# A change to a kernel

A Trainium2 kernel in raw Bass. Each change is traced through the code before it is run; then its result is given, and at the end why.

## The inputs

From the reference program:

~~~python
D_MODEL = 1024
BATCH = 1
SEQ = 512
DEPTH = 1
GRID_W = 64
CTX_LEN = 256
N_MIXERS = 4
N_MOD = 6
EPS = 1e-6
FFN_HIDDEN = -(-8 * D_MODEL // (3 * 256)) * 256
GLA_HEADS = 4
GLA_QK = D_MODEL // 2
GLA_VD = D_MODEL
GLA_DK = GLA_QK // GLA_HEADS
GLA_DV = GLA_VD // GLA_HEADS
GLA_RANK = 16
GLA_GATE_NORM = 16.0
GLA_CHUNK = 64
GLA_IN = 2 * GLA_QK + GLA_VD + D_MODEL + 2 * GLA_RANK
HY_SHORT = 3
HY_BANDS = 16
HY_EMB = 1 + 2 * HY_BANDS
HY_FILTER_DIM = 64
HY_DECAY_TARGET = 1e-2
HY_FAST_DECAY = 0.3
HY_SLOW_DECAY = 1.5
ML_HEADS = 4
ML_INNER = 2 * D_MODEL
ML_DH = ML_INNER // ML_HEADS
ML_BLOCK = 4
ML_NBLOCKS = ML_INNER // ML_BLOCK
ML_CONV = 3
ML_CHUNK = 64
S5_GROUP = 16
S5_GROUPS = D_MODEL // S5_GROUP
S5_STATE = 64
S5_DT_MIN = 1e-3
S5_DT_MAX = 1e-1
N_GLA = (DEPTH + 3) // N_MIXERS
N_HY = (DEPTH + 2) // N_MIXERS
N_ML = (DEPTH + 1) // N_MIXERS
N_S5 = DEPTH // N_MIXERS
MIX_WIDTH = D_MODEL
POOL_WIDTH = MIX_WIDTH // 2
POOL_WINDOWS = (2, 4, 8, 16)
RET_HEADS = 4
def setup_inputs(seed=0):
    out = dict(first_inputs(seed))
    for name, value in second_inputs(seed + 1).items():
        if name != "x":
            out[name + "_2"] = value
    return out
def setup_inputs(seed=0):
    import zlib
    import numpy as np
    out = dict(_drawn_inputs(seed))
    spreads = {}
    factors = {'gla_norm_g': 5.065,
     'ffn1_norm_2': 3.046,
     'pool_scale_2': 2.761,
     'ret_norm_2': 4.333,
     'ffn2_norm_2': 3.824}
    for name, (base, spread) in spreads.items():
        noise = np.random.default_rng([zlib.crc32(name.encode()), seed]).standard_normal(out[name].shape)
        drawn = base * np.exp(spread * noise) if base else spread * noise
        out[name] = jnp.asarray(drawn.astype(out[name].dtype))
    for name, factor in factors.items():
        out[name] = (out[name] * factor).astype(out[name].dtype)
    return out
~~~

## The kernel

This version passes the check below. Parts that the changes do not touch are left out, as marked.

~~~python
from contextlib import ExitStack, contextmanager
import numpy as np
import concourse.bass as bass
from concourse import mybir
ALU = mybir.AluOpType
ACT = mybir.ActivationFunctionType
F32 = mybir.dt.float32
F32R = mybir.dt.float32r
U32 = mybir.dt.uint32
P = 128
D = 1024
T = 512
TC = 256
KD = D // P
F = 2816
KF = F // P
UC = 256
CPU = UC // P
# ... lines 19 to 24 left out
NCH = T // CHUNK
GATE_NORM = 16.0
PAIRS = T // P
HR = 4
RCH = T // P
# ... lines 30 to 37 left out
    _n += _w
# ... lines 39 to 44 stand in the diff
    def expect(self, sem, more=1):
        self.n[sem] = self.n.get(sem, 0) + more
    def has(self, sem):
        return self.n.get(sem, 0) > 0
    def now(self, sem, back=0):
        value = self.n.get(sem, 0) - back
        assert value > 0, str(sem)
        if self.i is not None and self.per.get(sem, 0):
            value = self.i * self.per[sem] + value
        return value
    def next(self, sem, more=1):
        self.expect(sem, more)
        return self.now(sem)
    def upto(self, sem, value):
        self.n[sem] = max(value, self.n.get(sem, 0))
        return self.now(sem)
    @contextmanager
    def loop(self, turns, per):
        start = dict(self.n)
        with self.eng.Fori(0, turns) as i:
            self.i, self.per = i, per
            yield i
            self.i = None
        for sem, n in self.n.items():
            grown = n - start.get(sem, 0)
            assert grown == per.get(sem, 0), (str(sem), grown, per.get(sem, 0))
            self.n[sem] = start.get(sem, 0) + turns * grown
        self.per = {}
def build(nc, a):
    with ExitStack() as ctx:
        sems = {}
        def sem(name):
            if name not in sems:
                sems[name] = ctx.enter_context(nc.semaphore(name))
            return sems[name]
        top = [256]
        def place(name, shape, dtype=F32, at=None):
            size = int(np.prod(shape[1:])) * 4
            if at is None:
                at = top[0]
                top[0] += (size + 31) // 32 * 32
            assert at + size <= nc.sbuf_usable_end, (name, at, size)
            return nc.alloc_sbuf_tensor_at(name, shape, dtype, offset=at)
# ... lines 88 to 91 left out
        KB = 1024
        base = nc.sbuf_base
        top[0] = (base + 31) // 32 * 32
# ... lines 95 to 98 left out
        xT = place("xT", [P, KD, T])
        act_at = here(32 * KB)
        a_hi = place("a_hi", [P, KD, T], F32R, act_at)
        a_lo = place("a_lo", [P, KD, T], F32R, act_at + 16 * KB)
        y_ffn = place("y_ffn", [P, KD, T], F32, act_at)
        big = here(88 * KB)
        g_hi = place("g_hi", [P, KF, T], F32R, big)
# ... lines 106 to 135 left out
        vr = place("vr", [P, RCH, HR * P], F32, big + 48 * KB)
        gr = place("gr", [P, HR, T], F32, big + 56 * KB)
        trig = place("trig", [P, 2, T], F32, big + 64 * KB)
# ... lines 139 to 141 left out
        pool_u = [place(f"pool_u{s}", [P, T], F32, big + (77 + 2 * s) * KB) for s in range(4)]
# ... lines 143 to 146 left out
        tmp = [place(f"tmp{s}", [P, T]) for s in range(4)]
        col4 = place("col4", [P, 16])
        root4 = place("root4", [P, 16])
# ... lines 150 to 156 stand in the diff
        mod = place("mod", [P, 6 * KD, 2])
        gain = place("gain", [P, 5, KD])
        end16 = place("end16", [P, HG])
        sc = place("sc", [P, KD, 2])
# ... lines 161 to 168 stand in the diff
        raw_loaded = [sem(f"raw_loaded{s}") for s in range(2)]
        hi_done = [sem(f"weight_hi_done{s}") for s in range(2)]
        lo_done = [sem(f"weight_lo_done{s}") for s in range(2)]
# ... lines 172 to 178 left out
        mix_loaded, stored = sem("mix_constants_loaded"), sem("out_stored")
        const_set, silu_c_done, mods_done = sem("constants_set"), sem("silu_c_done"), sem("modulation_done")
        sq_streamed, sq_stream_used = sem("square_streamed"), sem("square_stream_used")
        var_done, root_done, diag_done = sem("mean_square_done"), sem("inverse_root_done"), sem("diagonal_done")
        y_squared, sum_step = sem("y_squared"), sem("square_sum_step")
        y_scaled, x_added = sem("y_scaled"), sem("x_added")
# ... lines 185 to 191 stand in the diff
        ctx_exp, ctx_key, ctx_tok = sem("context_exp_done"), sem("context_key_done"), sem("context_key_turned")
# ... lines 193 to 197 left out
        u_copied, pooled, mixed_hi, mixed_lo = sem("pool_input_copied"), sem("pooled_done"), sem("mixed_hi_done"), sem("mixed_lo_done")
        roped, ret_in, ret_scores = sem("rotated"), sem("retention_operand_done"), sem("retention_scores_done")
        ktok_done, r_state, v_copied = sem("key_turned"), sem("retention_state_done"), sem("v_copied")
        gate_silu, ret_sq = sem("gate_silu_done"), sem("retention_squared")
        sums_ready, roots_ready = sem("square_sums_ready"), sem("roots_spread")
        glr_ready, gates_ready = sem("low_rank_ready"), sem("gates_ready")
        ctx_keys_ready, ctx_state_ready = sem("context_keys_ready"), sem("context_state_ready")
# ... lines 205 to 211 stand in the diff
        half_summed, out_done = sem("half_pair_summed"), sem("out_chunk_done")
        def col(name, j=0, n=1):
            return cols[:, COLS[name] + j:COLS[name] + j + n]
        def flat(t):
            return t[:].rearrange("p a b -> p (a b)")
        def spread(ap, axis, shape):
            return ap.unsqueeze(axis).to_broadcast(shape)
# ... lines 219 to 224 left out
        def _(sp):
# ... lines 226 to 254 left out
            def ffn(w_in, w_out):
                both = {x[s]: 1 for x in (hi_done, lo_done) for s in range(2)}
                with cnt.loop(F // UC, both) as i:
                    for s in range(2):
                        load(s, w_in[bass.ds(i * 2 + s, 1)].rearrange("u p w -> p (u w)"))
                with cnt.loop(D // UC, {x: 2 for x in both}) as i:
                    for j, (k0, k1) in enumerate(OUT_PARTS):
                        src = w_out[bass.ds(i, 1), :, k0 * UC:k1 * UC].rearrange("u p w -> p (u w)")
                        load(j % 2, src, (k1 - k0) * UC)
            ffn(a["ffn0_in"], a["ffn0_out"])
            ffn(a["ffn1_in"], a["ffn1_out"])
# ... lines 266 to 272 stand in the diff
                load(n % 2, a["mix_out"][n])
            ffn(a["ffn2_in"], a["ffn2_out"])
            for m in range(KD):
                sp.wait_ge(out_done, m + 1)
# ... lines 277 to 279 left out
        def _(pool):
            cnt = Counts(pool)
            pool.wait_ge(const_set, 3)
# ... lines 283 to 290 stand in the diff
            filled = [False] * 8
# ... lines 292 to 295 left out
            def mm(out, lhs, rhs, first, last):
                return pe.matmul(out, lhs, rhs, start=first, stop=last, skip_group_check=True)
# ... lines 298 to 303 left out
            def mod_tile(j):
                pe.wait_ge(mod_loaded, cnt.next(mod_loaded, 16))
# ... lines 306 to 312 stand in the diff
                order = [(k, c) for k in range(KD) for c in range(CPU)] if by_chunk else \
                        [(k, c) for c in range(CPU) for k in range(KD)]
                for k, c in order:
                    if by_chunk is norm_lo and c == 0:
                        pe.wait_ge(norm_lo, cnt.next(norm_lo))
                    if by_chunk is mixed_lo and c == 0 and k >= KD - HR:
                        pe.wait_ge(mixed_lo, cnt.upto(mixed_lo, k + 1))
                    m = mm3(bank[banks[c]][:], weights(s, k, c), (acts[0][:, k], acts[1][:, k]), k == 0, k == KD - 1)
                    if k == KD - 1:
# ... lines 322 to 334 stand in the diff
                    ins = token_sums(b, 0, tmp[m % 2], n, m == 0, m == KD - 1)
                    ins.then_inc(sq_stream_used if m < KD - 1 else sums_ready, 1)
            def stats_summed(b):
                token_sums(b, 0, sq_sum, T, True, True).then_inc(sums_ready, 1)
                broadcast(b, T, tmp[3])
# ... lines 340 to 508 left out
            def double_norm():
                stats_summed(6)
                stats_streamed(5, T)
                broadcast(5, T, tmp[3])
            pe.wait_ge(sum_step, cnt.next(sum_step, KD))
            for b in range(4):
# ... lines 515 to 534 stand in the diff
                            if k1 == KF:
                                pe.wait_ge(gated, cnt.now(gated))
                            for c in range(CPU):
                                b = 4 + 2 * j + c
                                for k in range(k0, k1):
                                    m = mm3(bank[b][:], weights(s, k - k0, c), (g_hi[:, k], g_lo[:, k]), k == 0, k == KF - 1)
                                if k1 == KF:
# ... lines 542 to 565 stand in the diff
                    if n < 4:
# ... lines 567 to 573 stand in the diff
                pe.wait_ge(lo_done[n], cnt.next(lo_done[n]))
                pe.wait_ge(roped, cnt.upto(roped, CPU * (n + 3)))
# ... lines 576 to 622 left out
            def ret_stats_of(h):
                pe.wait_ge(ret_sq, cnt.next(ret_sq))
# ... lines 625 to 640 stand in the diff
                    ret_scores_of(h + 1)
                ret_stats_of(h - 1)
                ret_out_of(h)
                if h + 1 < HR:
                    ret_states_of(h + 1)
# ... lines 646 to 665 stand in the diff
            def split_hi(s):
                act.wait_ge(raw_loaded[s], cnt.next(raw_loaded[s], 16))
                nc.scalar.activation(flat(w_hi[s]), flat(w_raw[s]), ACT.Copy).then_inc(hi_done[s], 1)
            def stream_squares(src, n, summed=False):
                for m in range(KD):
                    if summed:
                        act.wait_ge(x_added, cnt.next(x_added))
                    if m >= 2:
                        act.wait_ge(sq_stream_used, cnt.next(sq_stream_used))
                    nc.scalar.activation(tmp[m % 2][:, 0:n], src[:, m], ACT.Square).then_inc(sq_streamed, 1)
                cnt.expect(sq_stream_used)
            def norm_his(dst, n, shift=None):
                for m in range(KD):
                    act.wait_ge(scaled, cnt.next(scaled))
                    if shift is None:
                        ins = nc.scalar.activation(dst[:, m], tmp[m % 2][:, 0:n], ACT.Copy)
                    else:
                        ins = nc.scalar.activation(dst[:, m], tmp[m % 2][:, 0:n], ACT.Identity, bias=shift(m))
                    ins.then_inc(norm_hi, 1)
            def copy_out(b, dst, s=None):
                act.wait_ge(ready[b], cnt.next(ready[b]))
                nc.scalar.activation(dst, bank[b][:], ACT.Copy).then_inc(s or free[b], 1)
# ... lines 688 to 800 left out
            for n in range(4):
                for c in range(CPU):
# ... lines 803 to 805 left out
                    if m >= 2:
                        act.wait_ge(sum_step, cnt.next(sum_step))
                    nc.scalar.activation(tmp[m % 2][:], bank[b][:], ACT.Square).then_inc(y_squared, 1)
                    nc.scalar.activation(y_gla[:, m], bank[b][:], ACT.Copy).then_inc(free[b], 1)
# ... lines 810 to 829 stand in the diff
                        act.wait_ge(unit_used[0], cnt.next(unit_used[0]))
                        split_hi(0)
                        act.wait_ge(unit_used[1], cnt.next(unit_used[1]))
                        split_hi(1)
                        if not (final and j == 1):
# ... lines 835 to 843 stand in the diff
                    out_body(True)
                else:
# ... lines 846 to 870 stand in the diff
                nc.scalar.activation(m_hi[:, g], bank[6][:], ACT.Copy, scale=col("pool_scale", g)).then_inc(mixed_hi, 1)
            def turned(h):
                act.wait_ge(ret_keys, cnt.next(ret_keys))
# ... lines 874 to 882 stand in the diff
                nc.scalar.activation(ret_sq_t[:], bank[h % 2][:], ACT.Square).then_inc(ret_sq, 1)
            def mixed_upper(h):
                act.wait_ge(scaled, cnt.next(scaled))
                nc.scalar.activation(m_hi[:, 4 + h], gr[:, h], ACT.Copy).then_inc(mixed_hi, 1)
# ... lines 887 to 896 left out
            mixed_upper(HR - 1)
            for n in range(4):
# ... lines 899 to 905 stand in the diff
            cnt = Counts(dve)
            V = nc.vector
            def split_lo(s):
                dve.wait_ge(hi_done[s], cnt.next(hi_done[s]))
                V.tensor_tensor(flat(w_lo[s]), flat(w_raw[s]), flat(w_hi[s]).bitcast(F32), ALU.subtract).then_inc(lo_done[s], 1)
            def mean_square(b, n, width):
                dve.wait_ge(sums_ready, cnt.next(sums_ready))
                V.tensor_scalar(col4[:, 0:n], bank[b][:, 0:n], 1.0 / width, EPS, ALU.mult, ALU.add).then_inc(var_done, 1)
            def diagonal(dst, n, c0=0):
                V.tensor_tensor(dst[:, 0:n * P].rearrange("p (t q) -> p t q", q=P), spread(ident[:], 1, [P, n, P]),
                                spread(root4[:, c0:c0 + n], 2, [P, n, P]), ALU.mult).then_inc(diag_done, 1)
            def stats(b, diag, n=PAIRS):
                mean_square(b, n, D)
                dve.wait_ge(root_done, cnt.next(root_done))
                diagonal(diag, n)
                dve.wait_ge(roots_ready, cnt.next(roots_ready))
# ... lines 922 to 1125 left out
            def double_norm(y, c, gains, shift=None):
                stats(6, tmp[3])
                for m in range(KD + 1):
                    if m < KD:
                        V.scalar_tensor_tensor(y[:, m], y[:, m], gain[:, c, m:m + 1], bank[6][:], ALU.mult, ALU.mult).then_inc(y_scaled, 1)
                        cnt.expect(y_scaled)
                    if m:
                        dve.wait_ge(y_scaled, cnt.now(y_scaled, 1 if m < KD else 0))
# ... lines 1134 to 1183 stand in the diff
                        V.tensor_tensor(hidden(g_lo, m0, c), tmp[2 + c][:], hidden(g_hi, m0, c).bitcast(F32), ALU.subtract).then_inc(gated, 1)
                        cnt.expect(gated)
                def out_body(i, final=False):
                    for j in range(2):
                        split_lo(1)
                        split_lo(0)
                        split_lo(1)
# ... lines 1191 to 1224 stand in the diff
                u = cur = pool_u[g]
                s, turn = 1, 0
# ... lines 1227 to 1237 left out
            def rotate(n):
                dst = kr if n < 4 else qr
                for c in range(CPU):
# ... lines 1241 to 1247 stand in the diff
                    V.tensor_tensor(t[64:128, :], b[0:64, :], trig[0:64, 1], ALU.mult)
                    V.tensor_tensor(dst[:, h], b[:], trig[:, 0], ALU.mult).then_inc(dve_step, 1)
# ... lines 1250 to 1260 stand in the diff
            rotate(3)
# ... lines 1262 to 1303 left out
            for g in range(4):
# ... lines 1305 to 1309 left out
                if g == 1:
# ... lines 1311 to 1321 stand in the diff
                if h + 1 < HR:
# ... lines 1323 to 1328 left out
            ret_norm(HR - 1)
# ... lines 1330 to 1341 stand in the diff
def _units(w):
    n = w.shape[1] // UC
# ... lines 1344 to 1363 left out
    trig = np.stack([np.concatenate([cos, cos]), np.concatenate([sin, -sin])], 1).astype(f)
# ... lines 1365 to 1390 left out
    mod = np.asarray(mod_w)[0]
# ... lines 1392 to 1429 left out
~~~

## The check

Each version is built for the chip and then run in the instruction-level simulator with its race detector on. The run must end, and the outputs must be finite and agree with the reference within bounds. A version can fail by a data race, a semaphore race, a deadlock, NaN or inf, wrong values, a read of memory that it has not written, or a refusal by the build. The simulator fills memory that was never written with NaN and refuses most reads of bytes that still belong to an earlier tile.

## Change 1, to the kernel above

~~~diff
--- before.py
+++ after.py
@@ -39,6 +39,7 @@
 NCOLS = _n
 GATE_ORDER = [d * HG + h for h in range(HG) for d in range(2)]
 ROOT_BANKS = (4, 5, 6, 3)
+LAG = 3
 class Counts:
     def __init__(self, eng):
         self.eng, self.n, self.i, self.per = eng, {}, None, {}
@@ -150,7 +151,7 @@
         power = place("power", [P, 16])
         dec_k = [[place(f"{x}0", [P, T]) for x in ("qd", "kd", "ke")],
                  [place(f"{x}1", [P, T], F32, big + (8 + 2 * j) * KB) for j, x in enumerate(("qd", "kd", "ke"))]]
-        sq_sum = dec_k[0][0]
+        sq_sum, sq_pool = dec_k[0][0], dec_k[0][2]
         ret_q, ret_k, ret_p = ([tmp[j], dec_k[0][i]] for i, j in enumerate((0, 1, 3)))
         ends = [place(f"ends{s}", [P, NCH]) for s in range(2)]
         cols = place("cols", [P, NCOLS])
@@ -161,8 +162,10 @@
         ident = place("ident", [P, P])
         ones = place("ones", [P, P])
         masks = place("masks", [P, 2, P])
+        reset_at = top[0]
         reset = place("reset", [P, T])
         one = place("one", [P, 1])
+        roots = place("roots", [P, T], F32, reset_at)
         bank = [ctx.enter_context(nc.psum_tensor(f"bank{b}", [P, T], F32)) for b in range(8)]
         ready = [sem(f"bank_ready{b}") for b in range(8)]
         free = [sem(f"bank_free{b}") for b in range(8)]
@@ -185,7 +188,10 @@
         scaled, norm_hi, norm_lo = sem("norm_scaled"), sem("norm_hi_done"), sem("norm_lo_done")
         silu_done, prod_done, gate_hi, gated = sem("silu_done"), sem("product_done"), sem("gated_hi_done"), sem("gated_done")
         chunk_done, sq_done = sem("chunk_done"), sem("chunk_squared")
-        pair_done = [sem(f"column_pair_done{j}") for j in range(2)]
+        pair_out = [sem(f"column_pair_out{j}") for j in range(2)]
+        gate_scaled, up_scaled = sem("gate_scaled"), sem("up_scaled")
+        roots_spread, roots_copied = sem("norm_roots_spread"), sem("norm_roots_copied")
+        pool_squared, gate_out = sem("pool_squared"), sem("retention_gate_scaled")
         rank_hi, rank_lo, glr_hi = sem("rank_hi_done"), sem("rank_lo_done"), sem("glr_hi_done")
         act_step, dve_step = sem("act_step"), sem("dve_step")
         abs_done, ln_done, log_gate, scanned = sem("abs_done"), sem("ln_done"), sem("log_gate_done"), sem("scan_done")
@@ -205,7 +211,7 @@
         scan_keys, scan_scores, kv_ready = sem("scan_keys_ready"), sem("scan_scores_ready"), sem("kv_ready")
         o_ready = sem("o_ready")
         silu_in, up_ready, out_ready = sem("ffn_gate_ready"), sem("ffn_up_ready"), sem("ffn_out_ready")
-        rope_ready, pool_mapped, mix_out = sem("rotation_input_ready"), sem("pool_mapped"), sem("mix_out_ready")
+        proj_ready, pool_mapped, mix_out = sem("projection_ready"), sem("pool_mapped"), sem("mix_out_ready")
         ret_keys, ret_scored, ret_kv, ret_o_ready = (sem("retention_keys_ready"), sem("retention_scores_ready"),
                                                      sem("retention_kv_ready"), sem("retention_out_ready"))
         log_min, ctx_end, ret_o = sem("log_gate_min_done"), sem("context_end_done"), sem("retention_out_gated")
@@ -266,7 +272,7 @@
             for n in range(10):
                 load(n % 2, a["mix_in"][n])
                 if n == 1:
-                    sp.wait_ge(chunk_done, 2 * KD)
+                    sp.wait_ge(pair_out[1], 6)
                     for dst, name in ((trig, "trig"), (decay, "decay"), (pool_w, "pool_w"), (pool_n, "pool_n")):
                         sp.dma_start(dst[:], a[name]).then_inc(mix_loaded, 16)
             for n in range(4):
@@ -283,8 +289,41 @@
             def inverse_root(n):
                 pool.wait_ge(var_done, cnt.next(var_done))
                 nc.gpsimd.tensor_tensor(root4[:, 0:n], col4[:, 0:n], power[:, 0:n], ALU.pow).then_inc(root_done, 1)
-            for n in (4, 2, 16, 4, 4, 4, 4, 4, 4, 4, 4, 4, 4, 4):
+            def add_squares(j, chunks):
+                for c in range(CPU):
+                    if c == 0:
+                        pool.wait_ge(chunk_done, cnt.next(chunk_done))
+                    else:
+                        pool.wait_ge(pair_out[j], cnt.next(pair_out[j]))
+                    pool.wait_ge(sum_step, cnt.now(sum_step))
+                    at = xT[:, chunks[c]]
+                    if len(at.shape) == 3:
+                        at = at.rearrange("p o t -> p (o t)")
+                    nc.gpsimd.tensor_tensor(sq_pool[:], at, at, ALU.mult).then_inc(pool_squared, 1)
+                    pool.wait_ge(pool_squared, cnt.next(pool_squared))
+                    nc.gpsimd.tensor_tensor(sq_sum[:], sq_sum[:], sq_pool[:], ALU.add).then_inc(sum_step, 1)
+                    cnt.expect(sum_step)
+            for n in (4, 2, 16, 4, 4):
                 inverse_root(n)
+            inverse_root(4)
+            for m in range(KD):
+                pool.wait_ge(y_scaled, KD + m + 1)
+                nc.gpsimd.tensor_tensor(xT[:, m], xT[:, m], y_ffn[:, m], ALU.add).then_inc(x_added, 1)
+            inverse_root(4)
+            cnt.expect(chunk_done, KD // 2)
+            cnt.expect(sum_step, 2 * KD)
+            for j in range(2):
+                cnt.expect(pair_out[j], 4)
+            with cnt.loop(2, {chunk_done: 2, pair_out[0]: 1, pair_out[1]: 1, sum_step: 4, pool_squared: 4}) as i:
+                for j in range(2):
+                    add_squares(j, [bass.ds(i * 4 + (2 * j + c), 1) for c in range(CPU)])
+            inverse_root(4)
+            for n in range(HR):
+                inverse_root(4)
+            for n in range(4):
+                add_squares(n % 2, (CPU * n, CPU * n + 1))
+            inverse_root(4)
+            inverse_root(4)
         @block.tensor
         def _(pe):
             cnt = Counts(pe)
@@ -306,7 +345,7 @@
                 for k in range(KD):
                     m = mm(bank[7][:, j:j + 1], mod_raw[:, k], sc[:, k, 0:1], k == 0, k == KD - 1)
                 m.then_inc(mod_used, 1)
-            def unit(s, banks, acts, by_chunk=None, says=None, tile=None):
+            def unit(s, banks, acts, by_chunk=None, says=None, tile=None, roots_to=None, streamed=False):
                 pe.wait_ge(lo_done[s], cnt.next(lo_done[s]))
                 for b in banks:
                     take(b)
@@ -322,13 +361,19 @@
                         m.then_inc(says or ready[banks[c]], 1)
                     if tile is not None and order.index((k, c)) == KD - 1:
                         mod_tile(tile)
+                    if roots_to is not None and order.index((k, c)) == KD - 1:
+                        broadcast(roots_to, T, tmp[3], roots_spread)
+                    if streamed and c == CPU - 1:
+                        pe.wait_ge(sq_streamed, cnt.next(sq_streamed))
+                        m = token_sums(5, 0, tmp[k % 2], T, k == 0, k == KD - 1)
+                        m.then_inc(sq_stream_used if k < KD - 1 else sums_ready, 1)
             def token_sums(b, col0, src, n, first, last):
                 for j in range(n // P):
                     m = mm(bank[b][:, col0 + j:col0 + j + 1], src[:, j * P:(j + 1) * P], ones[:, 0:1], first and j == 0, last)
                 return m
-            def broadcast(b, n, diag):
+            def broadcast(b, n, diag, says=roots_ready):
                 pe.wait_ge(diag_done, cnt.next(diag_done))
-                mm(bank[b][:, 0:n], ones[:], diag[:, 0:n], True, True).then_inc(roots_ready, 1)
+                mm(bank[b][:, 0:n], ones[:], diag[:, 0:n], True, True).then_inc(says, 1)
             def stats_streamed(b, n):
                 for m in range(KD):
                     pe.wait_ge(sq_streamed, cnt.next(sq_streamed))
@@ -515,20 +560,26 @@
                 take(b)
                 filled[b] = False
             double_norm()
-            def ffn(final=False):
-                def group(by_chunk=None):
-                    if cnt.has(silu_done):
-                        pe.wait_ge(silu_done, cnt.now(silu_done))
-                    unit(0, (0, 1), (a_hi, a_lo), by_chunk, silu_in)
-                    cnt.expect(silu_done, CPU)
-                    if cnt.has(gated):
-                        pe.wait_ge(gated, cnt.now(gated))
-                    unit(1, (2, 3), (a_hi, a_lo), None, up_ready)
-                    cnt.expect(gated, CPU)
+            def ffn(scaled=True, streamed=False, final=False):
+                gate_free, up_free = (gate_scaled, up_scaled) if scaled else (silu_done, gated)
+                def group(first=False):
+                    if cnt.has(gate_free):
+                        pe.wait_ge(gate_free, cnt.now(gate_free))
+                    unit(0, (0, 1), (a_hi, a_lo), norm_lo if first else None, silu_in, streamed=first and streamed)
+                    cnt.expect(gate_free, CPU)
+                    if first and scaled and not streamed:
+                        pe.wait_ge(sum_step, cnt.next(sum_step, KD))
+                        token_sums(5, 0, sq_sum, T, True, True).then_inc(sums_ready, 1)
+                    if cnt.has(up_free):
+                        pe.wait_ge(up_free, cnt.now(up_free))
+                    unit(1, (2, 3), (a_hi, a_lo), None, up_ready, roots_to=5 if first and scaled else None)
+                    cnt.expect(up_free, CPU)
+                    if scaled:
+                        cnt.expect(gated, CPU)
                     filled[0] = filled[1] = filled[2] = filled[3] = False
                 def out_body():
                     for j in range(2):
-                        pe.wait_ge(pair_done[j], cnt.now(pair_done[j]))
+                        pe.wait_ge(pair_out[j], cnt.now(pair_out[j]))
                         for q, (k0, k1) in enumerate(OUT_PARTS):
                             s = q % 2
                             pe.wait_ge(lo_done[s], cnt.next(lo_done[s]))
@@ -542,24 +593,25 @@
                                     m.then_inc(out_ready, 1)
                             if k1 < KF:
                                 m.then_inc(unit_used[s], 1)
-                        cnt.expect(pair_done[j])
-                group(norm_lo)
-                with cnt.loop(F // UC - 1, {lo_done[0]: 1, lo_done[1]: 1, silu_done: CPU, gated: CPU}):
+                        cnt.expect(pair_out[j])
+                group(True)
+                with cnt.loop(F // UC - 1, {lo_done[0]: 1, lo_done[1]: 1, gated: CPU, gate_free: CPU, up_free: CPU}):
                     group()
                 pe.wait_ge(gated, cnt.now(gated, CPU))
                 for j in range(2):
-                    cnt.expect(pair_done[j])
+                    cnt.expect(pair_out[j])
                 if final:
                     out_body()
                     out_body()
                 else:
-                    with cnt.loop(2, {lo_done[0]: 4, lo_done[1]: 4, pair_done[0]: 1, pair_done[1]: 1}):
+                    with cnt.loop(2, {lo_done[0]: 4, lo_done[1]: 4, pair_out[0]: 1, pair_out[1]: 1}):
                         out_body()
-                pe.wait_ge(pair_done[1], cnt.now(pair_done[1]))
-            ffn()
-            double_norm()
-            ffn()
-            stats_summed(6)
+            def x_summed():
+                pe.wait_ge(sum_step, cnt.next(sum_step, KD))
+                stats_summed(6)
+            ffn(scaled=False)
+            x_summed()
+            ffn(streamed=True)
             for n in range(6):
                 banks = ((0, 1), (2, 3))[n % 2]
                 if n >= 2:
@@ -567,7 +619,11 @@
                         pe.wait_ge(u_copied, cnt.upto(u_copied, CPU * (n - 1)))
                     else:
                         pe.wait_ge(roped, cnt.upto(roped, CPU * (n - 3)))
-                unit(n % 2, banks, (a_hi, a_lo), norm_lo if n == 0 else None, rope_ready if n >= 2 else None)
+                unit(n % 2, banks, (a_hi, a_lo), norm_lo if n == 0 else None, proj_ready,
+                     roots_to=6 if n == 1 else None)
+                if n == 0:
+                    pe.wait_ge(sum_step, cnt.next(sum_step, KD))
+                    token_sums(6, 0, sq_sum, T, True, True).then_inc(sums_ready, 1)
                 for b in banks:
                     filled[b] = False
             for n in range(2):
@@ -625,16 +681,16 @@
                 pe.wait_ge(mixed_lo, cnt.upto(mixed_lo, 4 + h))
                 token_sums(6, 0, ret_sq_t, T, True, True).then_inc(sums_ready, 1)
                 broadcast(6, T, ret_diag)
-            pe.wait_ge(v_copied, cnt.next(v_copied, 4))
+            pe.wait_ge(v_copied, cnt.next(v_copied, 8))
             filled[2] = filled[3] = False
             ret_scores_of(0)
-            unit(0, (2, 3), (a_hi, a_lo))
+            unit(0, (2, 3), (a_hi, a_lo), says=proj_ready)
             ret_states_of(0)
             ret_scores_of(1)
             ret_out_of(0)
             pe.wait_ge(gate_silu, cnt.next(gate_silu, CPU))
             filled[2] = filled[3] = False
-            unit(1, (2, 3), (a_hi, a_lo))
+            unit(1, (2, 3), (a_hi, a_lo), says=proj_ready)
             ret_states_of(1)
             for h in range(1, HR):
                 if h + 1 < HR:
@@ -646,20 +702,19 @@
             ret_stats_of(HR - 1)
             pe.wait_ge(ret_o, cnt.upto(ret_o, HR))
             pe.wait_ge(gate_silu, cnt.next(gate_silu, CPU))
-            base = [cnt.n.get(pair_done[j], 0) for j in range(2)]
+            base = [cnt.n.get(pair_out[j], 0) for j in range(2)]
             for n in range(4):
                 for b in range(4):
                     filled[b] = False
                 if n >= 2:
-                    pe.wait_ge(pair_done[n % 2], cnt.upto(pair_done[n % 2], base[n % 2] + 1))
+                    pe.wait_ge(pair_out[n % 2], cnt.upto(pair_out[n % 2], base[n % 2] + 1))
                 unit(n % 2, ((0, 1), (2, 3))[n % 2], (m_hi, m_lo), mixed_lo if n == 0 else None, mix_out)
             for j in range(2):
-                pe.wait_ge(pair_done[j], cnt.upto(pair_done[j], base[j] + 2))
+                pe.wait_ge(pair_out[j], cnt.upto(pair_out[j], base[j] + 2))
             for b in range(4):
                 filled[b] = False
-            stats_summed(6)
             ffn(final=True)
-            stats_summed(6)
+            x_summed()
         @block.scalar
         def _(act):
             cnt = Counts(act)
@@ -810,20 +865,32 @@
                 if n < 3:
                     split_hi(n % 2)
             cnt.expect(sum_step, 2)
-            def double_norm_act(shift):
-                stream_squares(xT, T, True)
-                norm_his(a_hi, T, shift)
-            def ffn(final=False):
-                def group():
+            def x_upper(gains):
+                for m in range(KD):
+                    done = pair_out[m // 2 % 2] if m % 2 else chunk_done
+                    act.wait_ge(done, cnt.next(done))
+                    nc.scalar.activation(a_hi[:, m], xT[:, m], ACT.Copy, scale=gains(m)).then_inc(norm_hi, 1)
+            def copy_roots(b):
+                act.wait_ge(roots_spread, cnt.next(roots_spread))
+                nc.scalar.activation(roots[:], bank[b][:], ACT.Copy).then_inc(roots_copied, 1)
+            def ffn(scaled=True, final=False):
+                def group(first=False):
                     split_hi(1)
-                    if cnt.has(gated):
+                    if first and scaled:
+                        copy_roots(5)
+                    if not scaled and cnt.has(gated):
                         act.wait_ge(gated, cnt.now(gated))
                     for c in range(CPU):
-                        act.wait_ge(silu_in, cnt.next(silu_in))
-                        nc.scalar.activation(tmp[c][:], bank[c][:], ACT.Silu).then_inc(silu_done, 1)
+                        if scaled:
+                            act.wait_ge(gate_scaled, cnt.next(gate_scaled))
+                            nc.scalar.activation(tmp[c][:], tmp[c][:], ACT.Silu).then_inc(silu_done, 1)
+                        else:
+                            act.wait_ge(silu_in, cnt.next(silu_in))
+                            nc.scalar.activation(tmp[c][:], bank[c][:], ACT.Silu).then_inc(silu_done, 1)
                     split_hi(0)
                     act.wait_ge(up_ready, cnt.next(up_ready, CPU))
-                    cnt.expect(gated, CPU)
+                    if not scaled:
+                        cnt.expect(gated, CPU)
                 def out_body(final=False):
                     for j in range(2):
                         split_hi(1)
@@ -835,9 +902,9 @@
                             act.wait_ge(unit_used[0], cnt.next(unit_used[0]))
                             split_hi(0)
                             act.wait_ge(out_ready, cnt.next(out_ready, CPU))
-                group()
-                with cnt.loop(F // UC - 1, {raw_loaded[0]: 16, raw_loaded[1]: 16, gated: CPU,
-                                            silu_in: CPU, up_ready: CPU}):
+                group(True)
+                with cnt.loop(F // UC - 1, {raw_loaded[0]: 16, raw_loaded[1]: 16, up_ready: CPU,
+                                            **({gate_scaled: CPU} if scaled else {silu_in: CPU, gated: CPU})}):
                     group()
                 if final:
                     out_body()
@@ -846,25 +913,37 @@
                     with cnt.loop(2, {raw_loaded[0]: 64, raw_loaded[1]: 64, unit_used[0]: 4, unit_used[1]: 2,
                                       out_ready: 2 * CPU}):
                         out_body()
-            double_norm_act(lambda m: mod[:, 3 * KD + m, 0:1])
+            stream_squares(xT, T, True)
+            norm_his(a_hi, T, lambda m: mod[:, 3 * KD + m, 0:1])
+            ffn(scaled=False)
+            for m in range(KD):
+                act.wait_ge(x_added, cnt.next(x_added))
+                nc.scalar.activation(a_hi[:, m], xT[:, m], ACT.Copy, scale=col("ffn1_g", m)).then_inc(norm_hi, 1)
+                if m >= 2:
+                    act.wait_ge(sq_stream_used, cnt.next(sq_stream_used))
+                nc.scalar.activation(tmp[m % 2][:], xT[:, m], ACT.Square).then_inc(sq_streamed, 1)
+            cnt.expect(sq_stream_used)
             ffn()
-            double_norm_act(None)
-            ffn()
-            norm_his(a_hi, T)
+            cnt.expect(chunk_done, KD // 2)
+            for j in range(2):
+                cnt.expect(pair_out[j], 4)
+            x_upper(lambda m: col("mix_g", m))
             split_hi(1)
-            for n in range(2):
-                for c in range(CPU):
-                    copy_out(2 * n + c, pool_u[CPU * n + c][:], u_copied)
-                split_hi(n)
+            act.wait_ge(proj_ready, cnt.next(proj_ready, CPU))
+            split_hi(0)
+            copy_roots(6)
+            act.wait_ge(proj_ready, cnt.next(proj_ready, CPU))
+            split_hi(1)
             for n in range(2, 6):
-                act.wait_ge(rope_ready, cnt.next(rope_ready, CPU))
+                act.wait_ge(proj_ready, cnt.next(proj_ready, CPU))
                 split_hi(n % 2)
             for n in range(2):
                 for b in (2 * n, 2 * n + 1):
-                    t = 2 * (b % 2)
                     act.wait_ge(ready[b], cnt.next(ready[b]))
-                    nc.scalar.activation(vr[:, t:t + 2, n * UC:(n + 1) * UC],
-                                         bank[b][:].rearrange("p (t e) -> p t e", t=2), ACT.Copy).then_inc(v_copied, 1)
+                    for j in range(2):
+                        t = 2 * (b % 2) + j
+                        nc.scalar.activation(vr[:, t, n * UC:(n + 1) * UC], bank[b][:, j * UC:(j + 1) * UC], ACT.Copy,
+                                             scale=root4[:, t:t + 1]).then_inc(v_copied, 1)
                 split_hi(n)
             for g in range(4):
                 act.wait_ge(pool_mapped, cnt.next(pool_mapped))
@@ -874,9 +953,9 @@
                 nc.scalar.activation(ret_kt[h % 2][:], bank[5][:], ACT.Copy).then_inc(ktok_done, 1)
             def gate_unit(n):
                 for c in range(CPU):
-                    act.wait_ge(ready[2 + c], cnt.next(ready[2 + c]))
-                    nc.scalar.activation(gr[:, CPU * n + c], bank[2 + c][:], ACT.Silu).then_inc(gate_silu, 1)
-                    cnt.expect(gate_silu)
+                    act.wait_ge(gate_out, cnt.next(gate_out))
+                    g = gr[:, CPU * n + c]
+                    nc.scalar.activation(g, g, ACT.Silu).then_inc(gate_silu, 1)
                 split_hi(n)
             def ret_square(h):
                 act.wait_ge(ret_o_ready, cnt.next(ret_o_ready))
@@ -899,7 +978,9 @@
                 act.wait_ge(mix_out, cnt.next(mix_out, CPU))
                 if n < 3:
                     split_hi(n % 2)
-            norm_his(a_hi, T)
+            x_upper(lambda m: col("ffn2_g", m))
+            for j in range(2):
+                cnt.expect(pair_out[j])
             ffn(final=True)
         @block.vector
         def _(dve):
@@ -1134,50 +1215,83 @@
                         V.tensor_tensor(xT[:, m - 1], xT[:, m - 1], y[:, m - 1], ALU.add).then_inc(x_added, 1)
                 stats(5, tmp[3])
                 norm_parts(xT, 5, gains, T, a_hi, a_lo, shift)
-            def sum_pair(banks, chunks, half, to_x, j):
+            def x_lower(m, gains):
+                dve.wait_ge(norm_hi, cnt.next(norm_hi))
+                V.scalar_tensor_tensor(a_lo[:, m], xT[:, m], gains(m), a_hi[:, m].bitcast(F32),
+                                       ALU.mult, ALU.subtract).then_inc(norm_lo, 1)
+                cnt.expect(norm_lo)
+            def x_roots(b):
+                mean_square(b, PAIRS, D)
+                dve.wait_ge(root_done, cnt.next(root_done))
+                diagonal(tmp[3], PAIRS)
+                dve.wait_ge(roots_copied, cnt.next(roots_copied))
+            def sum_pair(banks, chunks, half, to_x, j, squares):
                 dst = xT if to_x else y_ffn
+                at = [dst[:, chunks[c]] for c in range(CPU)]
+                if len(at[0].shape) == 3:
+                    at = [x.rearrange("p o t -> p (o t)") for x in at]
                 for c in range(CPU):
+                    out = pair_out[j] if c else chunk_done
                     if half:
                         dve.wait_ge(out_ready, cnt.next(out_ready))
                     else:
                         dve.wait_ge(mix_out, cnt.next(mix_out))
-                    at = dst[:, chunks[c]]
-                    if len(at.shape) == 3:
-                        at = at.rearrange("p o t -> p (o t)")
                     b = bank[banks[c]][:]
                     if not to_x:
-                        ins = V.tensor_scalar(at, b, 1.0, None, ALU.mult)
+                        V.tensor_scalar(at[c], b, 1.0, None, ALU.mult).then_inc(out, 1)
                     else:
-                        ins = V.scalar_tensor_tensor(at, b, 0.5 if half else 1.0, at, ALU.mult, ALU.add)
-                    ins.then_inc(chunk_done, 1)
-                    cnt.expect(chunk_done)
-                dve.wait_ge(pair_done[1 - j], cnt.now(pair_done[1 - j]))
+                        V.scalar_tensor_tensor(at[c], b, 0.5 if half else 1.0, at[c], ALU.mult, ALU.add).then_inc(out, 1)
+                    cnt.expect(out)
+                if not squares:
+                    cnt.expect(sum_step, CPU)
+                    return
+                dve.wait_ge(sum_step, cnt.now(sum_step))
                 for c in range(CPU):
-                    at = dst[:, chunks[c]]
-                    if len(at.shape) == 3:
-                        at = at.rearrange("p o t -> p (o t)")
-                    dve.wait_ge(chunk_done, cnt.now(chunk_done, 1 - c))
-                    V.tensor_tensor(tmp[c][:], at, at, ALU.mult).then_inc(sq_done, 1)
+                    out = pair_out[j] if c else chunk_done
+                    dve.wait_ge(out, cnt.now(out))
+                    V.tensor_tensor(tmp[c][:], at[c], at[c], ALU.mult).then_inc(sq_done, 1)
                     cnt.expect(sq_done)
                 for c in range(CPU):
                     dve.wait_ge(sq_done, cnt.now(sq_done, 1 - c))
-                    if c:
-                        dve.wait_ge(half_summed, cnt.now(half_summed))
-                    V.tensor_tensor(sq_sum[:], sq_sum[:], tmp[c][:], ALU.add).then_inc(pair_done[j] if c else half_summed, 1)
-                    cnt.expect(pair_done[j] if c else half_summed)
-            def ffn(to_x, final=False):
-                def group(m0):
+                    dve.wait_ge(sum_step, cnt.now(sum_step))
+                    V.tensor_tensor(sq_sum[:], sq_sum[:], tmp[c][:], ALU.add).then_inc(sum_step, 1)
+                    cnt.expect(sum_step)
+            def ffn(to_x, scaled=True, last_ffn=False):
+                def group(m0, first=False):
                     split_lo(1)
+                    if first and scaled:
+                        x_roots(5)
+                    if scaled:
+                        for c in range(CPU):
+                            dve.wait_ge(silu_in, cnt.next(silu_in))
+                            if cnt.has(gated):
+                                dve.wait_ge(gated, cnt.now(gated))
+                            V.tensor_tensor(tmp[c][:], bank[c][:], roots[:], ALU.mult).then_inc(gate_scaled, 1)
                     split_lo(0)
                     for c in range(CPU):
-                        dve.wait_ge(silu_done, cnt.next(silu_done))
                         dve.wait_ge(up_ready, cnt.next(up_ready))
-                        if cnt.has(gated):
-                            dve.wait_ge(gated, cnt.now(gated, 1 - c))
-                        V.tensor_tensor(tmp[2 + c][:], tmp[c][:], bank[2 + c][:], ALU.mult).then_inc(prod_done, 1)
-                        cnt.expect(prod_done)
-                        V.tensor_tensor(hidden(g_hi, m0, c), tmp[c][:], bank[2 + c][:], ALU.mult).then_inc(gate_hi, 1)
-                        cnt.expect(gate_hi)
+                        if scaled:
+                            V.tensor_tensor(tmp[2 + c][:], bank[2 + c][:], roots[:], ALU.mult).then_inc(up_scaled, 1)
+                            cnt.expect(up_scaled)
+                        else:
+                            cnt.expect(silu_in)
+                            dve.wait_ge(silu_done, cnt.next(silu_done))
+                            if cnt.has(gated):
+                                dve.wait_ge(gated, cnt.now(gated, 1 - c))
+                            V.tensor_tensor(tmp[2 + c][:], tmp[c][:], bank[2 + c][:], ALU.mult).then_inc(prod_done, 1)
+                            cnt.expect(prod_done)
+                            V.tensor_tensor(hidden(g_hi, m0, c), tmp[c][:], bank[2 + c][:], ALU.mult).then_inc(gate_hi, 1)
+                            cnt.expect(gate_hi)
+                    if scaled:
+                        for c in range(CPU):
+                            dve.wait_ge(silu_done, cnt.next(silu_done))
+                            dve.wait_ge(up_scaled, cnt.now(up_scaled, 1 - c))
+                            V.tensor_tensor(tmp[2 + c][:], tmp[2 + c][:], tmp[c][:], ALU.mult).then_inc(prod_done, 1)
+                            cnt.expect(prod_done)
+                        for c in range(CPU):
+                            dve.wait_ge(prod_done, cnt.now(prod_done, 1 - c))
+                            V.tensor_scalar(hidden(g_hi, m0, c), tmp[2 + c][:], 1.0, None, ALU.mult).then_inc(gate_hi, 1)
+                            cnt.expect(gate_hi)
                     for c in range(CPU):
                         dve.wait_ge(prod_done, cnt.now(prod_done, 1 - c))
                         dve.wait_ge(gate_hi, cnt.now(gate_hi, 1 - c))
@@ -1191,34 +1305,47 @@
                         if not (final and j == 1):
                             split_lo(0)
                         chunks = [bass.ds(i * 4 + (2 * j + c), 1) if not isinstance(i, int) else 4 * i + 2 * j + c for c in range(CPU)]
-                        sum_pair((4 + 2 * j, 5 + 2 * j), chunks, True, to_x, j)
+                        sum_pair((4 + 2 * j, 5 + 2 * j), chunks, True, to_x, j, last_ffn or not to_x)
                 def hidden(t, m0, c):
                     if isinstance(m0, int):
                         return t[:, m0 + c]
                     return t[:, bass.ds(m0 * CPU + (CPU + c), 1)].rearrange("p o t -> p (o t)")
                 for j in range(2):
-                    V.memset(sq_sum[:, j * (T // 2):(j + 1) * (T // 2)], 0.0).then_inc(pair_done[j], 1)
-                    cnt.expect(pair_done[j])
-                group(0)
+                    V.memset(sq_sum[:, j * (T // 2):(j + 1) * (T // 2)], 0.0).then_inc(pair_out[j], 1)
+                    cnt.expect(pair_out[j])
+                group(0, True)
                 with cnt.loop(F // UC - 1, {hi_done[0]: 1, hi_done[1]: 1, up_ready: CPU, silu_done: CPU,
-                                            prod_done: CPU, gate_hi: CPU, gated: CPU}) as i:
+                                            prod_done: CPU, gate_hi: CPU, gated: CPU, silu_in: CPU,
+                                            **({up_scaled: CPU} if scaled else {})}) as i:
                     group(i)
                 dve.wait_ge(gated, cnt.now(gated))
-                if final:
+                if last_ffn:
                     out_body(0)
                     out_body(1, True)
                 else:
-                    with cnt.loop(2, {hi_done[0]: 4, hi_done[1]: 4, out_ready: 2 * CPU, chunk_done: 2 * CPU,
-                                      sq_done: 2 * CPU, half_summed: 2, pair_done[0]: 1, pair_done[1]: 1}) as i:
+                    with cnt.loop(2, {hi_done[0]: 4, hi_done[1]: 4, out_ready: 2 * CPU, chunk_done: 2,
+                                      sum_step: 2 * CPU, pair_out[0]: 1, pair_out[1]: 1,
+                                      **({} if to_x else {sq_done: 2 * CPU})}) as i:
                         out_body(i)
             double_norm(y_gla, 2, lambda m: gain[:, 3, m:m + 1], lambda m: mod[:, 3 * KD + m, 0:1])
-            ffn(False)
-            double_norm(y_ffn, 4, lambda m: col("ffn1_g", m))
+            ffn(False, scaled=False)
+            stats(6, tmp[3])
+            for m in range(KD + LAG):
+                if m < KD:
+                    V.scalar_tensor_tensor(y_ffn[:, m], y_ffn[:, m], gain[:, 4, m:m + 1], bank[6][:],
+                                           ALU.mult, ALU.mult).then_inc(y_scaled, 1)
+                if m >= LAG:
+                    x_lower(m - LAG, lambda m: col("ffn1_g", m))
             ffn(True)
-            stats(6, tmp[3])
-            norm_parts(xT, 6, lambda m: col("mix_g", m), T, a_hi, a_lo)
+            for m in range(KD):
+                x_lower(m, lambda m: col("mix_g", m))
             split_lo(1)
-            dve.wait_ge(mix_loaded, 64)
+            x_roots(6)
+            def pool_input(n):
+                for c in range(CPU):
+                    b = CPU * n + c
+                    dve.wait_ge(proj_ready, cnt.next(proj_ready))
+                    V.tensor_tensor(pool_u[b][:], bank[b][:], roots[:], ALU.mult).then_inc(u_copied, 1)
             def pooling(g):
                 w = WINDOWS[g]
                 dve.wait_ge(u_copied, cnt.next(u_copied))
@@ -1241,7 +1368,7 @@
                     b = bank[2 * (n % 2) + c]
                     t = tmp[c]
                     h = CPU * (n % 2) + c
-                    dve.wait_ge(rope_ready, cnt.next(rope_ready))
+                    dve.wait_ge(proj_ready, cnt.next(proj_ready))
                     if cnt.has(roped):
                         dve.wait_ge(roped, cnt.now(roped, 1 if c == 0 else 0))
                     V.tensor_tensor(t[0:64, :], b[64:128, :], trig[64:128, 1], ALU.mult)
@@ -1250,11 +1377,16 @@
                     dve.wait_ge(dve_step, cnt.next(dve_step))
                     V.tensor_tensor(dst[:, h], dst[:, h], t[:], ALU.add).then_inc(roped, 1)
                     cnt.expect(roped)
+            pool_input(0)
             split_lo(0)
+            pool_input(1)
+            dve.wait_ge(mix_loaded, 64)
             pooling(0)
             split_lo(1)
             pooling(1)
             split_lo(0)
+            V.tensor_tensor(trig[:], trig[:], spread(roots[:], 1, [P, 2, T]), ALU.mult).then_inc(dve_step, 1)
+            dve.wait_ge(dve_step, cnt.next(dve_step))
             rotate(2)
             pooling(2)
             split_lo(1)
@@ -1311,11 +1443,17 @@
                     ret_inputs(1)
                 if g == 2:
                     split_lo(1)
+            def gate_input(n):
+                for c in range(CPU):
+                    dve.wait_ge(proj_ready, cnt.next(proj_ready))
+                    V.tensor_tensor(gr[:, CPU * n + c], bank[2 + c][:], roots[:], ALU.mult).then_inc(gate_out, 1)
             ret_decayed_scores(0)
+            gate_input(0)
             ret_state(0)
             split_lo(0)
             ret_decayed_scores(1)
             ret_gated(0)
+            gate_input(1)
             ret_state(1)
             split_lo(1)
             for h in range(1, HR):
@@ -1330,12 +1468,12 @@
             V.memset(sq_sum[:], 0.0).then_inc(dve_step, 1)
             dve.wait_ge(dve_step, cnt.next(dve_step))
             for n in range(4):
-                sum_pair((2 * (n % 2), 2 * (n % 2) + 1), (CPU * n, CPU * n + 1), False, True, n % 2)
+                sum_pair((2 * (n % 2), 2 * (n % 2) + 1), (CPU * n, CPU * n + 1), False, True, n % 2, False)
                 if n < 3:
                     split_lo(n % 2)
-            stats(6, tmp[3])
-            norm_parts(xT, 6, lambda m: col("ffn2_g", m), T, a_hi, a_lo)
-            ffn(True, final=True)
+            for m in range(KD):
+                x_lower(m, lambda m: col("ffn2_g", m))
+            ffn(True, last_ffn=True)
             stats(6, tmp[3])
             for m in range(KD):
                 V.scalar_tensor_tensor(y_ffn[:, m], xT[:, m], col("final_g", m), bank[6][:], ALU.mult, ALU.mult).then_inc(out_done, 1)
~~~

### Trace

1. Hunks in order.
- `LAG = 3`.
- `sq_pool` is an alias of `dec_k[0][2]`.
- `roots` is laid over `reset`.
- `pair_done` becomes `pair_out`, and new semaphores are added.
- `rope_ready` becomes `proj_ready`.
- SP waits for `pair_out[1]` 6.
- Pool gains `add_squares` and the x addition.
- PE: `unit` gains `roots_to` and `streamed`; `broadcast` takes `says`; `ffn` gains `scaled`; the mix part sums squares after unit 0; the last `stats_summed` calls change.
- ACT: `x_upper`, `copy_roots`, in-place Silu, V scaled by `root4`.
- DVE: `x_lower`, `x_roots`, a new `sum_pair`, a scaled `ffn`, `pool_input`, `trig` times `roots`, `gate_input`.

2. Does `roots` overwrite a neighbour? `reset_at = top[0]` stands directly before `place("reset", [P, T])`, and both are [P, T] F32. `one` lies after it. `roots` is first written in the second FFN, after the GLA scan whose name `reset` bears. The `reset` readers are in left-out lines, but the DVE has by then waited through the first FFN. No overlap shows.

3. Do Pool's `inverse_root` calls still match? Old: 14 calls. New: 5 + 1 + 1 + 1 + 4 + 1 + 1 = 14. The order is three early ones and two in `double_norm`, then `stats(6)` after FFN 0, the streamed roots of FFN 1, the mix roots, four retention norms, FFN 2's roots, and the final norm. They match.

4. FFN 1 streaming. ACT per m waits `x_added`, writes `a_hi[:, m]`, then `tmp[m % 2]`. `y_ffn` shares `act_at` with `a_hi`, but Pool's read of `y_ffn[:, m]` precedes `x_added`. PE per k waits `norm_lo`, does c = 0 and 1, then waits `sq_streamed` and increments `sq_stream_used`. DVE's `x_lower(m - LAG)` waits `norm_hi`. For m = 0, 1 and 7 there is no cycle: of PE's steps ACT at m = 2 needs only k = 0, which needs `norm_lo` 0 and ACT's own square of m = 0. DVE reaches `x_lower(0)` after four `y_ffn` products, which depend on nothing later.

5. First scaled group. PE order: unit 0, sums into bank 5, unit 1 with the broadcast after eight (k, c) steps. DVE: `split_lo(1)`, then `x_roots(5)`, which waits for sums, Pool's root and `roots_copied`. `lo_done[1]` is already on its way, so unit 1 can start and reach the broadcast. ACT does `split_hi(1)` before `copy_roots(5)`. It closes without a cycle.

6. Loop constants on the scaled DVE: per trip `silu_in` 2, `up_ready` 2, `up_scaled` 2, `silu_done` 2, `prod_done` 2, `gate_hi` 2, `gated` 2, and one each of `hi_done`. The dictionary agrees. The out loop has `chunk_done` 2 (one per pair), `sum_step` 4, `pair_out` 1 each, and `sq_done` 4 only when `not to_x`. Pool's loop also agrees: `chunk_done` 2, `sum_step` 4, `pool_squared` 4. ACT's and PE's dictionaries match their bodies.

7. Absolute counts. `pair_out[1]` after FFN 0: memset 1 + 2 = 3; FFN 1: memset 4, then 6. SP's 6 is right, as is ACT's `expect(..., 4)` before `x_upper`. Mix raises it to 8 and FFN 2's memset to 9, which ACT's extra `expect` covers. `sum_step`: GLA 8, FFN 0 16 (DVE), FFN 1 24 (Pool), mix 32 (Pool), FFN 2 40 (DVE). PE waits for 8, 16, 24, 32, 40.

8. Can `sum_step`, raised by two engines, be met by the wrong one? DVE's squares run in FFN 0 and FFN 2 only. In FFN 2 `dve.wait_ge(sum_step, cnt.now(sum_step))` asks for 32 before any DVE increment, and Pool starts at 16. The phases stay apart.

9. Mix projections. `proj_ready` for DVE: 4 from `pool_input`, 8 from `rotate`, 4 from `gate_input` = 16; PE gives 12 + 4. V's `root4[:, t:t + 1]` is read before the first retention norm can give Pool a new `var_done`, since that norm needs output computed from V. The scale is a [128,1] pointer operand, which the Trainium skill's ScalarE page allows. This closes.

10. Now the life of `sq_sum` across phases. FFN 0: memset, then DVE adds, then `x_summed` reads it; DVE's `stats(6)` waits `roots_ready`, which PE raises after that read. So FFN 1's memset comes after the read. FFN 1: Pool adds start after `chunk_done`, a later DVE increment than both memset halves. Mix: `V.memset(sq_sum[:], 0.0).then_inc(dve_step, 1)` is waited for before the first `sum_pair`. These three are ordered.

11. FFN 2 is different. Its statistics are the mix sums, and PE takes them inside `group(True)`: unit 0, then `pe.wait_ge(sum_step, cnt.next(sum_step, KD))` (32), then `token_sums(5, 0, sq_sum, T, True, True)`. Does DVE keep `sq_sum` until then? DVE after the mix pairs runs `x_lower(m, ...)` for eight chunks and then calls `ffn(True, last_ffn=True)`. Its first statements, before `group(0, True)`, are still `V.memset(sq_sum[:, j * (T // 2):(j + 1) * (T // 2)], 0.0).then_inc(pair_out[j], 1)`. The wait for the sums, `x_roots(5)`, stands inside the group, after the memsets.

12. Which waits stand before those memsets? The mix `sum_pair` calls have `squares` False: they do `cnt.expect(sum_step, CPU)` and return, without waiting. `split_lo` waits `hi_done`. `x_lower` waits `norm_hi`, raised by ACT after `chunk_done` and `pair_out`, both DVE increments. None comes from Pool's adds or PE's `token_sums`. The old code had `stats(6, tmp[3])` at this place, which waited `roots_ready`; the diff removes it.

13. On the other side, Pool's last add reads and writes `sq_sum` after `pair_out[1]` 8, and it waits only for `pool_squared`. PE waits for `sum_step` 32, a Pool increment, and for this phase's eight `norm_lo` increments, raised before the memsets. Nothing orders the memset after Pool's adds or after PE's read, or the reverse. In time, Pool has a square and an add per chunk still to do, so the memset is likely to land among the adds, leaving sums short as well.

14. FFN 1's memset does not share this fault, since FFN 1's squares go through `tmp`. Mix unit 0's read of `sq_sum` is followed on DVE by `x_roots(6)` before any reuse as `ret_q[1]`. The last norm's read follows DVE's own `sum_step` increments.

15. Forecast: build and early phases should go through; at the entry of FFN 2 DVE's memset of `sq_sum` is unordered against Pool's accumulation and PE's read, on every schedule. The race detector should meet this before the comparison could show wrong values, so a data race comes first.

Verdict before the run: it fails with a data race (chance of passing: 4 in 100).

### Result

The version failed with a data race.

~~~text
RaceCondition: Single-core race (core 0)
WRITE(qd0_138) without proper synchronization with prior op WRITE(qd0_138) which is Pool instruction #57, but this WRITE is only synchronized with Pool instructions through #41.
Prior Instruction I-709 :  PL TensorTensor wait:S[pool_squared]>=16 out=[dt.float32@qd0_138_set:[[512, 128], [1, 512]]] in=[dt.float32@qd0_138_set:[[512, 128], [1, 512]], dt.float32@ke0_140_set:[[512, 128], [1, 512]]] op=AluOpType.add  update:S[square_sum_step]++1
Current Instruction I-8326 : DVE Memset out=[dt.float32@qd0_138_set:[[512, 128], [1, 256]]] mode=Const constant=0  update:S[column_pair_out0]++1
~~~

## Trying a fix

Steps 11 to 13 found it: the DVE Memset of qd0, which is sq_sum, meets Pool's add #57, while DVE has synchronized only through #41. That leaves FFN 2's memsets before the wait in x_roots(5). They have to follow it, hence also PE's token_sums.

~~~diff
--- before.py
+++ after.py
@@ -1311,8 +1311,8 @@
                         return t[:, m0 + c]
                     return t[:, bass.ds(m0 * CPU + (CPU + c), 1)].rearrange("p o t -> p (o t)")
+                group(0, True)
                 for j in range(2):
                     V.memset(sq_sum[:, j * (T // 2):(j + 1) * (T // 2)], 0.0).then_inc(pair_out[j], 1)
                     cnt.expect(pair_out[j])
-                group(0, True)
                 with cnt.loop(F // UC - 1, {hi_done[0]: 1, hi_done[1]: 1, up_ready: CPU, silu_done: CPU,
                                             prod_done: CPU, gate_hi: CPU, gated: CPU, silu_in: CPU,
~~~

In FFN 2 the memsets now follow x_roots(5), whose sums_ready and root_done waits cover PE's read and Pool's adds. The order of pair_out increments on DVE is unchanged, and no wait inside the first group needs them, so no count or cycle moves. FFN 0 and FFN 1 still clear before their sums. The remaining risk is a fault in FFN 2 or the final norm that the stop hid, or a value bound missed. Chance of passing: 86 in 100.

The patched version passed the check.

The check met no race once the memsets followed `group(0, True)`; it was a simulator run, and the patched version was not run on a chip. The patch cures the fault. It gives up clearing `sq_sum` ahead of the first group, in FFN 0 and FFN 1 too, where that early clear was already ordered. For FFN 2, right after `x_roots(5)` would also do.

## Why change 1 failed

The rule comes from the code and the message: an overwrite of `sq_sum` must be ordered, directly or through a chain of waits, after the last read and the last write of it on every other engine. The memset also stands in the passing kernel. There DVE did the adds itself, and `stats(6, tmp[3])` waited for PE's read first.

A chip could be harmed too: the Trainium skill's architecture page says engines run in parallel and meet only through semaphores, so the memset can wipe partial sums of squares (not run).

The trace in hindsight. The forecast was right. Steps 11 to 13 decided it, and they hold. Recounted against the code: 14 inverse roots, `pair_out[1]` 3, 6, 8, 9, `sum_step` 8 to 40, `proj_ready` 16; all agree.

Step 2 rested on left-out readers of `reset`. Step 13's "likely to land among the adds" is a thought about time, which the message does not show. The message names Pool's add; PE's unordered read, named in step 13, has the same cause, and the patched version orders it too. That version's pass means that the checker saw no race in what steps 4 to 10 traced.

To carry over. When accumulation moves to another engine or a norm's wait moves later, check that each clear of the shared accumulator is still ordered after its last add and its last read.
